# A change to a kernel

A Trainium2 kernel in raw Bass. Each change is traced through the code before it is run; then its result is given, and at the end why.

## The inputs

From the reference program:

~~~python
D_MODEL = 2048
BATCH = 1
SEQ = 256
DEPTH = 1
DEC_BATCH = 8
DEC_SEQ = 8
PAST_LEN = 256
PAGE_SIZE = 128
N_HEADS = 16
HEAD_DIM = D_MODEL // N_HEADS
KV_HEADS = 4
Q_PER_KV = N_HEADS // KV_HEADS
IDX_HEADS = 16
IDX_DIM = 64
TOPK_MAX = 256
Q_BLOCK = 64
N_BUCKETS = 32
MAX_DISTANCE = 128
HG_EXPAND = 128
HG_HEADS = D_MODEL // HG_EXPAND
HG_DK = HG_EXPAND
HG_DV = D_MODEL // HG_HEADS
HG_CHUNK = 32
MEM_LEN = 256
X_HEADS = 4
X_HEAD_DIM = D_MODEL // X_HEADS
D_FF = 11 * D_MODEL // 4
CONV_W = 3
EPS = 1e-6
A_WIDTH = N_HEADS * HEAD_DIM
KV_WIDTH = KV_HEADS * HEAD_DIM
B_WIDTH = HG_HEADS * HG_DV
HG_KWIDTH = HG_HEADS * HG_DK
MERGE_WIDTH = A_WIDTH
MIX_SIZES = (A_WIDTH, KV_WIDTH, KV_WIDTH, IDX_HEADS * IDX_DIM, IDX_HEADS, IDX_DIM,
             HG_KWIDTH, HG_KWIDTH, B_WIDTH, B_WIDTH, MERGE_WIDTH, MERGE_WIDTH)
MIX_WIDTH = sum(MIX_SIZES)
kernel_name = 'hybrid_dsa_hgrn2_memxattn_convffn_step'
~~~

The reference program's inputs, by name, type and shape:

~~~text
x_prompt: float32 [1, 256, 2048]
x_sample: float32 [8, 8, 2048]
mem_prompt: float32 [1, 256, 2048]
cache_k: float32 [1, 20, 128, 4, 128]
cache_v: float32 [1, 20, 128, 4, 128]
cache_idx_k: float32 [1, 20, 128, 64]
cache_mem_k: float32 [1, 8, 256, 4, 512]
cache_mem_v: float32 [1, 8, 256, 4, 512]
state_hgrn: float32 [1, 8, 16, 128, 128]
state_conv: float32 [1, 8, 2, 5632]
page_table: int32 [8, 2]
rel_bias: float32 [32, 16]
hg_lb: float32 [2, 2048]
g_pre_mix: float32 [1, 2048]
w_in: float32 [1, 2048, 16464]
hg_norm: float32 [1, 2048]
w_out: float32 [1, 2048, 2048]
g_post_mix: float32 [1, 2048]
g_pre_x: float32 [1, 2048]
g_mem: float32 [1, 2048]
w_xq: float32 [1, 2048, 2048]
w_xk: float32 [1, 2048, 2048]
w_xv: float32 [1, 2048, 2048]
w_xo: float32 [1, 2048, 2048]
g_post_x: float32 [1, 2048]
g_pre_ffn: float32 [1, 2048]
w_up: float32 [1, 2048, 11264]
conv_w: float32 [1, 3, 5632]
conv_b: float32 [1, 5632]
w_down: float32 [1, 5632, 2048]
g_post_ffn: float32 [1, 2048]
~~~

## The kernel

This version passes the check below. Parts that the changes do not touch are left out, as marked.

~~~python
import math
from contextlib import ExitStack
import numpy as np
# ... lines 4 to 9 stand in the diff
AX = mybir.AxisListType
P = 128
D = 2048
KD = D // P
SEQ = 256
DB, DT = 8, 8
NS = DB * DT
T = SEQ + NS
# ... lines 18 to 27 left out
NB, NHG = 32, 16
XH, XD = 4, 4
FF = 5632
FT = FF // P
LV = 7
LVS = 3
R = 4
DOWN_K = FT // R
EPS = 1e-6
NEG = -1e30
O_Q, O_K, O_V, O_IQ, O_IW, O_IK = 0, 2048, 2560, 3072, 4096, 4112
O_HQ, O_HF, O_HI, O_HG, O_GA, O_GB = 4176, 6224, 8272, 10320, 12368, 14416
DIST0 = PAST + DT - 1
# ... lines 41 to 51 left out
CONST = {}
# ... lines 53 to 56 left out
    CONST[_name] = (_at, _cols)
# ... lines 58 to 97 left out
class Steps:
    def __init__(self, eng, sem):
        self.eng, self.sem, self.base, self.n = eng, sem, 0, 0
    def did(self, ins):
        ins.then_inc(self.sem, 1)
        self.n += 1
    def sync(self):
        self.eng.wait_ge(self.sem, self.base + self.n)
    def then(self, ins):
        self.did(ins)
        self.sync()
    def enter(self, it, per):
        self.start, self.per = self.base + self.n, per
        self.base, self.n = self.start + it * per, 0
    def leave(self, count):
        assert self.n == self.per, (self.n, self.per)
        self.base, self.n = self.start + count * self.per, 0
def hybrid_layer(nc, A, O, const_dram):
    ctx = ExitStack()
    with ctx:
# ... lines 118 to 124 stand in the diff
        top = [0]
        def take(*shape):
# ... lines 127 to 138 stand in the diff
        def const(name, rows=P):
            o, n = CONST[name]
            return consts[0:rows, o:o + n]
        ident, ones = const("ident"), const("ones")
        level = const("level").rearrange("p (l t) -> p l t", l=8)
        level_s = const("level_s", NS).rearrange("p (l t) -> p l t", l=4)
        causal = const("causal").rearrange("p (a k) -> p a k", a=2)
        par = take(3, P)
# ... lines 147 to 154 stand in the diff
        var = take(T)
        ntmp = take(T)
        sqbuf = take(2, T)
        BASE = top[0]
# ... lines 159 to 161 left out
        MIX = top[0]
# ... lines 163 to 171 left out
        top[0] = C0
# ... lines 173 to 189 left out
        top[0] = C0
        x_rows = take(3, D)
        TA = top[0]
        top[0] = C0 - 1024 - 4096
        top[0] = C0 + 1024
# ... lines 195 to 207 left out
        top[0] = C0 - 4096
# ... lines 209 to 211 left out
        top[0] = TA
        m_rows = take(2, D)
        junk = hT.rearrange("p a b -> p (a b)")[:, 0:D]
# ... lines 215 to 221 stand in the diff
        hq = take(T)
        vh = take(3, P)
# ... lines 224 to 239 left out
        o_n = take(T)
        o_r = take(T)
# ... lines 242 to 253 stand in the diff
        pxT = take(2, MEM)
        pp = take(2, XH, MEM)
        ppT = take(2, 2 * SEQ)
        smx2 = take(8, 4)
# ... lines 258 to 265 stand in the diff
        cvt = take(2, T)
        zb = take(2, T)
# ... lines 268 to 274 stand in the diff
            x_loaded mem_loaded const_loaded par_loaded pages_loaded wik_loaded ikpage_loaded rel_loaded
            slab_used bank_free act_step dve_step pool_step small_set
# ... lines 277 to 281 left out
            q_staged v_staged bm_ready s_mm s_read s_max s_exp s_prob p_T p_evac pv_mm o_evac
            kv_loaded0 kv_loaded1 kt_T kt_evac b_staged
# ... lines 284 to 290 stand in the diff
            """.split()}
        N = type("Semaphores", (), S)
        slab_ready = [sem(f"slab{j}_ready") for j in range(R)]
# ... lines 294 to 298 left out
        B_HG = 64
        B_OUT = B_HG + 6 * NHG
        B_XQ, B_XO = B_OUT + KD, B_OUT + 2 * KD
# ... lines 302 to 307 stand in the diff
        TOK = [(0, P), (P, P), (SEQ, NS)]
        x_rows_of = [A["x_prompt"][0, 0:P], A["x_prompt"][0, P:SEQ], A["x_sample"].rearrange("b t d -> (b t) d")]
# ... lines 310 to 324 left out
        def two_back(it, per, g):
            return it * per + max(g - 1, 0)
        block = ctx.enter_context(nc.Block())
        @block.sync
        def _(sp):
# ... lines 330 to 332 left out
            def slab(s, j, src):
                sp.wait_ge(N.slab_used, s - (R - 1))
                sp.dma_start(ring[:, j], src).then_inc(slab_ready[j], 16)
# ... lines 336 to 339 left out
            for j in range(R):
                sp.dma_start(ring[:, j], w_in[:, :, O_IQ + j * P:O_IQ + (j + 1) * P]).then_inc(slab_ready[j], 16)
# ... lines 342 to 349 left out
            with sp.Fori(0, NHG // 2) as it:
                for e in range(2):
                    for g, col in enumerate((O_HF, O_HQ, O_HI, O_HG, O_GA, O_GB)):
                        n = 6 * e + g
                        slab(it * 12 + B_HG + n, n % R, w_in[:, :, ds(it * (2 * P) + col + e * P, P)])
                        if g == 4:
                            sp.wait_ge(N.head_done, two_back(it, 2, e))
# ... lines 357 to 359 left out
            sp.wait_ge(N.head_done, NHG)
            sp.wait_ge(N.state_sent, 32 * NHG)
# ... lines 362 to 384 left out
            sp.wait_ge(N.vx_evac, KD + DB)
# ... lines 386 to 392 left out
            with sp.Fori(0, KD) as it:
                for j in range(R):
                    sp.wait_ge(N.slab_used, it * R + B_DOWN + j - (R - 1))
                    sp.dma_start(ring[:, j, 0:DOWN_K], w_down[:, j * DOWN_K:(j + 1) * DOWN_K, ds(it * P, P)])\
                      .then_inc(slab_ready[j], 16)
# ... lines 398 to 407 left out
        def _(pe):
            mm, tr = nc.tensor.matmul, nc.tensor.transpose
            def project(s0, tiles, rhs, n=T):
                with pe.Fori(0, tiles // R) as it:
                    for j in range(R):
                        pe.wait_ge(slab_ready[j], it * 16 + 16 * (s0 // R + 1))
# ... lines 414 to 419 stand in the diff
                pe.wait_ge(N.bank_free, free)
                for m, (t0, rows) in enumerate(tiles):
                    for k in range(KD):
                        last = mm(bank(j % 2)[0:rows, m * P:(m + 1) * P], xx[:, k, t0:t0 + rows], ring[:, j, k, :],
                                  start=k == 0, stop=k == KD - 1)
                last.then_inc(N.slab_used, 1)
# ... lines 426 to 466 left out
            mm(bank(4)[:, 64:64 + NS], const("heads_of", H), iwT[0:H, SEQ:T], start=True, stop=True).then_inc(N.iw_T, 1)
# ... lines 468 to 484 left out
            def sample_scores(b):
                if b >= 2:
                    pe.wait_ge(N.sidx_relu, b - 1)
                mm(bank(6 + b % 2)[:, 0:L_S], iq_s[:, b], ik_all[:, b], start=True, stop=True).then_inc(N.sidx_mm, 1)
# ... lines 489 to 577 left out
            def head(it, e):
# ... lines 579 to 582 left out
                def project_one(g):
                    ready, j, free = tile(g)
                    pe.wait_ge(slab_ready[j], ready)
                    pe.wait_ge(N.bank_free, free)
                    for k in range(KD):
                        last = mm(bank(j % 2)[:, 0:T], ring[:, j, k, :], hT[:, k, :], start=k == 0, stop=k == KD - 1)
                    last.then_inc(N.slab_used, 1)
                project_one(0)
                project_one(1)
                ready, j, free = tile(2)
                project_rows(ready, j, free, hT, TOK)
                project_one(3)
                pe.wait_ge(N.head_done, it * 2 + e)
# ... lines 596 to 612 left out
                mm(bank(4)[:, 0:P], keN[:, 0], vh[:, 0], start=True, stop=True).then_inc(N.s1_mm, 1)
# ... lines 614 to 625 left out
                for b in range(DB):
                    c = slice(SEQ + b * DT, SEQ + (b + 1) * DT)
                    last = mm(o[:, c], s_old[:, e, b], qb[:, c], start=False, stop=b == DB - 1, skip_group_check=True)
# ... lines 629 to 631 left out
                mm(bank(7)[:, 0:T], ones, osq, start=True, stop=True).then_inc(N.ss_mm, 1)
            with pe.Fori(0, NHG // 2) as it:
                head(it, 0)
                head(it, 1)
            def norm_sums(i, pre):
                pe.wait_ge(N.n_sum, i + 1)
                mm(bank(2)[:, 0:T], ones, sqacc, start=True, stop=True).then_inc(N.n_mm, 1)
                if pre:
                    for f in range(KD):
                        pe.wait_ge(N.n_sq, i * KD + f + 1)
# ... lines 642 to 651 stand in the diff
                    last = tr(bank(2 + c % 2)[:, dt * P:(dt + 1) * P],
                              kx[:, e, c % 2, (c // 2) * 512 + dt * P:(c // 2) * 512 + (dt + 1) * P], ident)
# ... lines 654 to 656 left out
            def sample_chunk(it, e, c):
                chunk_evac_wait((it * 2 + e) * 4, c)
                x, mt = c // 2, c % 2
                for dt in range(XD):
                    last = mm(bank(0)[:, ds(it * 64 + mt * 256 + e * 32 + x * 8, 8)], kxT[:, mt, dt],
                              qx[:, 4 * x + dt, ds(it * 16 + SEQ + e * DT, DT)], start=dt == 0, stop=dt == XD - 1)
                if c == 7:
                    last.then_inc(N.kx_used, 1)
            with pe.Fori(0, DB // 2) as it:
# ... lines 666 to 694 left out
            for x in range(XH):
# ... lines 696 to 704 left out
                for dt in range(XD):
                    n = x * XD + dt
                    if n >= 2:
                        pe.wait_ge(N.vx_evac, n - 1)
# ... lines 709 to 718 left out
            with pe.Fori(0, DB // 2) as it:
                for e in range(2):
                    pe.wait_ge(kx_loaded[e], it * 16 + 6 * 16)
                    pe.wait_ge(N.vx_evac, it * 2 + max(e - 1, 0) + 16)
                    for n in range(KD):
                        for mt in range(2):
                            last = mm(bank(2 + e)[:, n * DT:(n + 1) * DT], kx[:, e, mt, n * P:(n + 1) * P],
# ... lines 726 to 740 stand in the diff
                    pe.wait_ge(N.bank_free, it * 2 + B_DOWN + e + FREE - 1)
                    for j in range(R):
                        pe.wait_ge(slab_ready[j], it * 32 + 16 * (B_DOWN // R + e + 1))
                        for k in range(DOWN_K):
                            kk = j * DOWN_K + k
                            last = mm(bank(e)[:, 0:T], ring[:, j, k, :], yT[:, kk, :], start=kk == 0, stop=kk == FT - 1)
                        last.then_inc(N.slab_used, 1)
            norm_sums(2, False)
            for f in range(FT):
# ... lines 750 to 752 left out
                last = tr(bank(4 + g % 2)[0:18, c * P:(c + 1) * P], conv_new[:, f, :], ident)
                if c == 3:
                    last.then_inc(N.cn_T, 1)
            pe.wait_ge(N.n_x, 3 * KD)
# ... lines 757 to 766 left out
        def _(dve):
# ... lines 768 to 776 left out
            V.tensor_scalar(small[:, 8:13], small[:, 0:5], 1.0 / D, EPS, ALU.mult, ALU.add).then_inc(N.var_ready, 1)
# ... lines 778 to 793 left out
            V.tensor_tensor(t2_, l1, t0_, ALU.subtract).then_inc(N.lb_max, 1)
# ... lines 795 to 806 left out
            for f in range(KD - 2):
                dve.wait_ge(N.row_T, 3 * f + 1)
                V.tensor_copy(xT[:, f], bank(f % 2)[:, 0:T]).then_inc(N.x_evac, 1)
            dve.wait_ge(N.idx_zero, 2)
            dve.wait_ge(N.bank_free, 8 + FREE)
# ... lines 812 to 820 left out
            for n in range(16):
# ... lines 822 to 824 left out
                for hp in range(2):
                    dst = score[:, qt, 0:kk] if j == 0 and hp == 0 else score_t[:, (2 * n + hp) % 4, 0:kk]
# ... lines 827 to 836 left out
            def top(w, rounds, rows):
# ... lines 838 to 907 left out
            def head(it, e):
                k1 = it * 2 + e + 1
                s0 = it * 12 + B_HG + 6 * e + FREE
                dve.wait_ge(N.bank_free, s0 + 1)
# ... lines 912 to 914 left out
                V.tensor_scalar(f_e, f_k, pcol[:, 1:2], pcol[:, 0:1], ALU.mult, ALU.add).then_inc(N.f_ready, 1)
# ... lines 916 to 935 left out
                dve.wait_ge(N.bank_free, s0 + 2)
# ... lines 937 to 942 left out
                for b in range(3):
                    rows, nl, w = (P, LV + 1, P) if b < 2 else (NS, LVS + 1, NS)
                    src = (bank(2 + 2 * b, 2) if b < 2 else bank(6)[0:NS, 0:nl * NS]).rearrange("p (l t) -> p l t", l=nl)
# ... lines 946 to 954 left out
                dve.wait_ge(N.state_sent, it * 64 + 32 * e)
# ... lines 956 to 963 left out
                V.tensor_scalar(osq, bank(7)[:, 0:T], 1.0 / P, EPS, ALU.mult, ALU.add).then_inc(N.v_ready, 1)
                dve.wait_ge(N.bank_free, s0 + 6)
                st.did(V.tensor_scalar(gate[:, 0:2], gate[:, 0:2], 1.0, None, ALU.add))
                st.sync()
                st.then(V.scalar_tensor_tensor(gate[:, 1], gate[:, 2], 1.0, gate[:, 1], ALU.add, ALU.mult))
# ... lines 969 to 971 left out
                st.then(refine(o_r, osq, ntmp))
# ... lines 973 to 975 left out
                st.then(V.tensor_tensor(gate[:, 0], gate[:, 0], zq[:, ds(it * 2 + e, 1)].rearrange("p o t -> p (o t)"), ALU.mult))
                V.tensor_tensor(uT[:, ds(it * 2 + e, 1)].rearrange("p o t -> p (o t)"), gate[:, 0], o_n, ALU.add)\
                    .then_inc(N.head_done, 1)
            with dve.Fori(0, NHG // 2) as it:
                st.enter(it, 2 * HEAD_STEPS)
                head(it, 0)
# ... lines 982 to 987 stand in the diff
                    st.enter(it, 4)
                    for e in range(2):
                        y = hT[:, ds(it * 2 + e, 1)].rearrange("p o t -> p (o t)")
                        dve.wait_ge(N.bank_free, it * 2 + free0 + e + 1)
                        st.then(V.tensor_tensor(ntmp, y, y, ALU.mult))
                        st.then(V.tensor_tensor(sqacc, sqacc, ntmp, ALU.add))
                st.leave(KD // 2)
                V.memset(rstd[:, 0:1], 0.0).then_inc(N.n_sum, 1)
            def post_norm(i, nv, g_post, g_pre, mmv):
                dve.wait_ge(N.n_mm, mmv)
                V.tensor_scalar(var, bank(2)[:, 0:T], 1.0 / D, EPS, ALU.mult, ALU.add).then_inc(N.n_var, 1)
                dve.wait_ge(N.n_seed, nv)
                dve.wait_ge(N.n_var, nv)
                st.then(refine(rstd, var, ntmp))
                for f in range(KD):
                    V.scalar_tensor_tensor(hT[:, f], hT[:, f], g_post[:, f:f + 1], rstd, ALU.mult, ALU.mult)\
                        .then_inc(N.n_t, 1)
                if g_pre is None:
                    return
                dve.wait_ge(N.n_mm, mmv + KD)
                V.tensor_scalar(var, bank(3)[:, 0:T], 1.0 / D, EPS, ALU.mult, ALU.add).then_inc(N.n_var, 1)
                dve.wait_ge(N.n_seed, nv + 1)
# ... lines 1010 to 1027 stand in the diff
            evac_even(None, 0, 64)
            dve.wait_ge(N.kx_used, 9)
            for qt in range(2):
# ... lines 1031 to 1040 left out
                V.tensor_tensor(pp[:, qt], pp[:, qt], smx2[:, qt, :].rearrange("p (x o) -> p x o", o=1)
                                .broadcast_to([P, XH, MEM]), ALU.mult).then_inc(N.px_prob, 1)
            dve.wait_ge(N.sx_exp, 2)
# ... lines 1044 to 1050 stand in the diff
            V.tensor_copy(conv_old.rearrange("p f c -> p (f c)")[:, 512:FT * 16], bank(5)[:, 0:FT * 16 - 512])\
# ... lines 1052 to 1081 stand in the diff
                m, g = i // 4, i % 4
                rows = TOK[m][1]
# ... lines 1084 to 1086 left out
        def _(act):
# ... lines 1088 to 1090 left out
            def met():
                act.wait_ge(N.const_loaded, 16)
            for g, r0, src in parameter_rows(A):
                act.dma_start(par_rows[r0:r0 + src.shape[0], g, :], src).then_inc(N.par_loaded, 16)
# ... lines 1095 to 1109 left out
            for f in range(KD):
                if f >= KD - 2:
                    act.wait_ge(N.row_T, 3 * f + 1)
                    F(xT[:, f], bank(f % 2)[:, 0:T], ACT.Copy).then_inc(N.bank_free, 1)
                act.wait_ge(N.row_T, 3 * f + 2)
                F(hT[:, f], bank(2 + f % 2)[:, 0:T], ACT.Copy, scale=G_PRE_MIX[:, f:f + 1]).then_inc(N.h_evac, 1)
                act.wait_ge(N.row_T, 3 * f + 3)
                F(mT[:, f], bank(4 + f % 2)[:, 0:MEM], ACT.Copy, scale=G_MEM[:, f:f + 1]).then_inc(N.m_evac, 1)
            def evacuate(s0, tiles, dst, n=T):
                with act.Fori(0, tiles // 2) as it:
                    for e in range(2):
                        act.wait_ge(N.slab_used, it * 2 + s0 + e + 1)
                        met()
                        F(dst[:, ds(it * 2 + e, 1), 0:n].rearrange("p o t -> p (o t)"), bank(e)[:, 0:n], ACT.Copy)\
                            .then_inc(N.bank_free, 1)
# ... lines 1125 to 1133 left out
            for j in range(R):
                act.wait_ge(N.slab_used, B_V + j + 1)
                F(vN[:, 0:2, j * P:(j + 1) * P], bank(j % 2)[:, 0:2 * P].rearrange("p (m c) -> p m c", m=2), ACT.Copy)
                F(vN[0:NS, 2, j * P:(j + 1) * P], bank(j % 2)[0:NS, 2 * P:3 * P], ACT.Copy).then_inc(N.bank_free, 1)
# ... lines 1138 to 1155 left out
            for which, dst in ((0, new_mk), (1, new_mv)):
                with act.Fori(0, 4) as it:
                    act.wait_ge(N.memo_sent, it * 16 + 64 * which)
                    for j in range(R):
                        act.wait_ge(N.slab_used, it * R + B_MEM + 16 * which + j + 1)
                        F(mem_out[:, :, j * P:(j + 1) * P], bank(j % 2)[:, 0:2 * P].rearrange("p (m c) -> p m c", m=2), ACT.Copy)\
                            .then_inc(N.bank_free, 1)
# ... lines 1163 to 1179 left out
            with act.Fori(0, KVH) as it:
                act.wait_ge(N.s_mm, it * QPK)
                met()
                F(qs, zq[:, ds(it * QPK, QPK), 0:SEQ], ACT.Copy).then_inc(N.q_staged, 1)
# ... lines 1184 to 1188 left out
            with act.Fori(0, DB // 2) as it:
                for e in range(2):
# ... lines 1191 to 1195 left out
                    F(rep_b[0:NS, e], const("spread", NS)[:, ds(it * 256 + e * P, P)], ACT.Copy).then_inc(N.b_staged, 1)
# ... lines 1197 to 1209 left out
            def head(it, e):
                k1 = it * 2 + e + 1
                s0 = it * 12 + B_HG + 6 * e
                def b(g):
                    return bank((6 * e + g) % 2)
                act.wait_ge(N.slab_used, s0 + 1)
                F(f_e, b(0)[:, 0:T], ACT.Exp, scale=-1.0).then_inc(N.bank_free, 1)
                act.wait_ge(N.f_ready, k1)
                F(eb, f_e, ACT.Ln).then_inc(N.logf_ready, 1)
                act.wait_ge(N.slab_used, s0 + 2)
                F(hq, b(1)[:, 0:T], ACT.Copy).then_inc(N.bank_free, 1)
# ... lines 1221 to 1225 left out
                act.wait_ge(N.slab_used, s0 + 3)
                st.did(F(vh[:, 0:2], b(2)[:, 0:2 * P].rearrange("p (m c) -> p m c", m=2), ACT.Copy))
                F(vh[0:NS, 2], b(2)[0:NS, 2 * P:3 * P], ACT.Copy).then_inc(N.bank_free, 1)
                act.wait_ge(N.slab_used, s0 + 4)
                act.wait_ge(N.head_done, it * 2 + e)
                st.did(F(hgr, b(3)[:, 0:T], ACT.Copy))
                F(gate[:, 2], b(3)[:, 0:T], ACT.Exp, scale=-1.0).then_inc(N.bank_free, 1)
# ... lines 1233 to 1235 left out
                act.wait_ge(N.slab_used, s0 + 5)
                F(gate[:, 0], b(4)[:, 0:T], ACT.Exp, scale=-1.0).then_inc(N.bank_free, 1)
# ... lines 1238 to 1241 left out
                act.wait_ge(N.slab_used, s0 + 6)
                F(gate[:, 1], b(5)[:, 0:T], ACT.Exp, scale=-1.0).then_inc(N.bank_free, 1)
# ... lines 1244 to 1246 left out
            with act.Fori(0, NHG // 2) as it:
                st.enter(it, 2 * 7)
                head(it, 0)
                head(it, 1)
            st.leave(NHG // 2)
            def seed(nv):
# ... lines 1253 to 1258 stand in the diff
                    for f in range(KD):
                        act.wait_ge(N.n_x, i * KD + f + 1)
                        if f >= 2:
# ... lines 1262 to 1272 stand in the diff
                    act.wait_ge(N.kx_T, cc + 1)
                    F(kxT[:, 1].rearrange("p a b -> p (a b)"), bank(3), ACT.Copy).then_inc(N.kx_eact, 1)
            with act.Fori(0, DB // 2) as it:
# ... lines 1276 to 1289 left out
            for x in range(XH):
                act.wait_ge(N.px_T, x + 1)
                F(ppT[:, x % 2], bank(2 + x % 2), ACT.Copy).then_inc(N.px_evac, 1)
                for dt in range(XD):
                    n = x * XD + dt
                    act.wait_ge(N.vx_mm, n + 1)
                    F(qx[:, n, 0:SEQ], bank(4 + n % 2)[:, 0:SEQ], ACT.Copy).then_inc(N.vx_evac, 1)
            act.wait_ge(N.sx_pT, 1)
            F(pxT.rearrange("p a b -> p (a b)"), bank(6), ACT.Copy).then_inc(N.sx_pevac, 1)
            with act.Fori(0, DB // 2) as it:
                for e in range(2):
                    act.wait_ge(N.vx_mm, it * 2 + e + KD + 1)
# ... lines 1302 to 1322 stand in the diff
                    met()
                    F(hT[:, ds(it * 2 + e, 1)].rearrange("p o t -> p (o t)"), bank(e)[:, 0:T], ACT.Copy)\
                        .then_inc(N.bank_free, 1)
            norm(2, 5, 0, False)
            for g in range(FT // 4):
# ... lines 1328 to 1335 left out
        def _(pool):
            G = nc.gpsimd
# ... lines 1338 to 1344 left out
            G.memset(ikz, 0.0).then_inc(N.idx_zero, 1)
            G.memset(iq_s, 0.0).then_inc(N.idx_zero, 1)
# ... lines 1347 to 1351 left out
            pool.wait_ge(N.bank_free, B_QQ + FREE)
            for dst, src in ((new_k, key_out[:, 0:2]), (new_ks, key_out[0:NS, 2]), (new_v, vN[:, 0:2]),
                             (new_vs, vN[0:NS, 2]), (new_ik, ik_out[:, 0:2]), (new_iks, ik_out[0:NS, 2])):
                pool.dma_start(dst, src).then_inc(N.out_sent, 16)
# ... lines 1356 to 1371 left out
            def page_loads(pool_it, e, first):
                for pg in range(NPG):
                    at = pool_it * 4 + (2 * e + pg) if not first else 2 * e + pg
                    src = pages[0:1, ds(at, 1)] if not first else pages[0:1, at:at + 1]
# ... lines 1376 to 1382 left out
            with pool.Fori(0, KVH) as it:
                for g in range(QPK):
                    pool.wait_ge(N.s_read, two_back(it, QPK, g))
                    hrow = toep[:, ds(it * QPK + g, 1), :].rearrange("p o k -> p (o k)")
                    G.tensor_tensor(bm[:, g % 2, 0:P], hrow[:, P:SEQ], sel_p[:, 0, 0:P], ALU.add).then_inc(N.bm_ready, 1)
                    G.tensor_tensor(bm[:, g % 2, P:384], hrow, sel_p[:, 1, :], ALU.add).then_inc(N.bm_ready, 1)
# ... lines 1389 to 1392 left out
            with pool.Fori(0, NHG // 2) as it:
                for e in range(2):
                    k1 = it * 2 + e + 1
                    pool.wait_ge(N.head_done, it * 2 + e)
                    pool.wait_ge(N.o_evac, H + DB)
                    G.tensor_copy(pcol, head_par[:, ds(it * 2 + e, 1), :].rearrange("p o c -> p (o c)"))\
                        .then_inc(N.pcol_ready, 1)
                    pool.wait_ge(N.bank_free, it * 12 + B_HG + 6 * e + 3 + FREE)
                    G.tensor_tensor(v_m[0:NS], vh[0:NS, 2].rearrange("p (o v) -> p o v", o=1).broadcast_to([NS, DB, P]),
                                    const("seq_of", NS).rearrange("p (b o) -> p b o", o=1).broadcast_to([NS, DB, P]),
                                    ALU.mult).then_inc(N.vm_ready, 1)
                    pool.wait_ge(N.st_ready, k1)
# ... lines 1405 to 1416 stand in the diff
                    f = ds(it * 2 + e, 1)
                    pool.wait_ge(N.y_done, two_back(it, 2, e))
                    G.tensor_copy(pcf[:, e], conv_par[:, f, :].rearrange("p o c -> p (o c)")).then_inc(N.ctx_ready, 1)
                    G.tensor_copy(a_ext[:, e, SEQ + 2:].rearrange("p (b t) -> p b t", t=DT + 2)[:, :, 0:2],
                                  conv_old[:, f, :].rearrange("p o (b t) -> p (o b) t", t=2)).then_inc(N.ctx_ready, 1)
            add_residual(2)
            pool.wait_ge(N.out_sent, 96)
            pool.wait_ge(N.state_sent, 32 * NHG)
            pool.wait_ge(N.memo_sent, 128)
OUT_SHAPES = {
    "y_prompt": (1, SEQ, D), "y_sample": (DB, DT, D),
# ... lines 1428 to 1430 left out
    "new_hgrn_prompt": (1, 1, NHG, P, P), "new_hgrn_sample": (1, DB, NHG, P, P),
# ... lines 1432 to 1446 left out
~~~

## The check

Each version is built for the chip and then run in the instruction-level simulator with its race detector on. The run must end, and the outputs must be finite and agree with the reference within bounds. A version can fail by a data race, a semaphore race, a deadlock, NaN or inf, wrong values, a read of memory that it has not written, or a refusal by the build. The simulator fills memory that was never written with NaN and refuses most reads of bytes that still belong to an earlier tile. The race detector takes semaphore waits and drains, with what follows from them, as order. Queue order serves between TensorE's matmuls and transposes, except in the row-tile case below; on another engine it does not order a compute instruction's write after an earlier compute instruction's read, whatever the distance. It also counts as data races, when nothing orders them, two engines on one PSUM bank and 32-partition quadrant, reads included; two matmuls from different row tiles of one tiling mode into one bank and quadrant; and two Pool instructions in which different Q7 cores both read or both write the same 16 partitions, the cores being counted from each operand's start partition. A wait on an engine's compute instruction covers its earlier compute instructions. Most reads of SBUF or PSUM bytes last written under another tensor's name are refused, padding included.

## Change 1, to the kernel above

~~~diff
--- before.py
+++ after.py
@@ -4,6 +4,7 @@
 import concourse.bass as bass
 from concourse import mybir
 FP32 = mybir.dt.float32
+FP32R = mybir.dt.float32r
 I32 = mybir.dt.int32
 ALU = mybir.AluOpType
 ACT = mybir.ActivationFunctionType
@@ -118,7 +119,8 @@
         def sem(name):
             return ctx.enter_context(nc.semaphore(name))
         ds = bass.ds
-        arena = ctx.enter_context(nc.sbuf_tensor("arena", [P, 53120], FP32))
+        arena_at = -(-nc.sbuf_base // 64) * 64
+        arena = ctx.enter_context(nc.sbuf_tensor("arena", [P, 53184], FP32))
         pages = ctx.enter_context(nc.sbuf_tensor("pages", [1, DB * NPG], I32))
         psum = ctx.enter_context(nc.psum_tensor("psum", [P, 8 * 512], FP32))
         bias_dram = nc.dram_tensor("bias_by_distance", (H, P, NDIST), FP32, kind="Internal").ap()
@@ -127,12 +129,21 @@
             n = int(np.prod(shape))
             a = arena[:, top[0]:top[0] + n]
             top[0] += n
-            assert top[0] <= 53120, (top[0])
+            assert top[0] <= 53184, (top[0])
             if len(shape) == 2:
                 a = a.rearrange("p (a b) -> p a b", a=shape[0])
             elif len(shape) == 3:
                 a = a.rearrange("p (a b c) -> p a b c", a=shape[0], b=shape[1])
             return a
+        def at_top(name, dtype, *shape):
+            return nc.alloc_sbuf_tensor_at(name, [P] + list(shape), dtype, offset=arena_at + 4 * top[0])[:]
+        def take_split(name, *shape):
+            whole, low = at_top(name + "_whole", FP32, *shape), at_top(name + "_low", FP32R, *shape)
+            return take(*shape), whole, low
+        def take_high(name, *shape):
+            high = at_top(name, FP32R, *shape)
+            take(*shape)
+            return high
         def bank(i, n=1):
             return psum[:, 512 * i:512 * (i + n)]
         consts = take(NCONST)
@@ -147,8 +158,8 @@
         head_par = take(NHG, 3)
         conv_par = take(FT, 4)
         xT = take(KD, T)
-        hT = take(KD, T)
-        ring = take(R, KD, P)
+        hT, h_whole, h_lo = take_split("h", KD, T)
+        ring, w_whole, w_lo = take_split("w", R, KD, P)
         small = take(64)
         sqacc = take(T)
         rstd = take(T)
@@ -215,7 +226,7 @@
         diag = take(5, P)
         par_rows = zq.rearrange("p a b -> p (a b)")[:, 0:384].rearrange("p (g c) -> p g c", g=3)
         top[0] = MIX
-        uT = take(KD, T)
+        uT, u_whole, u_lo = take_split("u", KD, T)
         f_e = take(T)
         f_k = take(T)
         f_b = take(T)
@@ -242,12 +253,14 @@
         pcol = take(3)
         TF = top[0]
         top[0] = BASE
-        qx = take(KD, T)
-        uX = MIX
+        qx, q_whole, q_lo = take_split("q", KD, T)
         top[0] = MIX + KD * T
         kx = take(2, 2, D)
+        x_hi = take_high("x_high", KD, T)
+        w_hi = take_high("w_high", 2, KD, P)
+        SPLIT_AT = top[0] - KD * T - 2 * KD * P
+        top[0] = CONST["level"][0]
         kxT = take(2, XD, P)
-        TOPX = top[0]
         top[0] = MIX
         sxT = take(2, 4 * MEM // 4)
         px = take(2, MEM)
@@ -258,8 +271,12 @@
         assert top[0] <= MIX + KD * T
         top[0] = BASE
         yT = take(FT, T)
+        top[0] = BASE + 3 * D
         conv_rows = take(FF)
+        assert top[0] <= BASE + FT * T
+        top[0] = CONST["level"][0]
         conv_old = take(FT, 16)
+        top[0] = BASE + FT * T
         conv_new = take(FT, 18)
         a_ext = take(2, SEQ + 2 + DB * (DT + 2))
         cv = take(2, T)
@@ -268,7 +285,7 @@
         gl = take(2, T)
         pcf = take(2, 4)
         x_out = conv_rows
-        TJ = top[0]
+        assert top[0] <= SPLIT_AT
         top[0] = BASE
         y_rows = take(3, D)
         S = {n: sem(n) for n in """
@@ -284,7 +301,7 @@
             f_ready logf_ready d_ready e_ready qk_ready a_mm aT_ready ke_T keN_ready s1_mm s1_ready st_mm
             vm_ready o_mm osq_ready ss_mm v_ready r_seed st_ready state_sent head_done pcol_ready
             sold_loaded0 sold_loaded1
-            n_sum n_mm n_var n_seed n_t n_x n_sq n_done
+            n_sum n_mm n_var n_seed n_t n_x n_sq n_h slab_hi slab_lo in_hi in_lo
             kx_loaded0 kx_loaded1 kx_T kx_edve kx_eact kx_used sx_evac sx_T sx_max sx_exp sx_prob sx_pT sx_pevac
             px_max px_exp px_prob px_T px_evac vx_mm vx_evac
             conv_loaded conv_T conv_evac ctx_ready c_ready g_ready y_done cn_T cn_evac xo_T xo_edve xo_eact final_sent
@@ -302,6 +319,10 @@
         B_UP = B_XO + KD
         B_DOWN = B_UP + 2 * FT
         B_END = B_DOWN + R * KD
+        SPLIT_OUT = 4
+        SPLIT_XQ = SPLIT_OUT + KD
+        SPLIT_XO = SPLIT_XQ + 4
+        SPLIT_UP = SPLIT_XO + KD
         FREE = 2
         ATT_S = float(P) ** -0.5
         X_S = float(512) ** -0.5
@@ -414,6 +435,18 @@
                         pe.wait_ge(N.bank_free, it * R + s0 + j + FREE - 1)
                         for k in range(KD):
                             last = mm(bank(j % 2)[:, 0:n], ring[:, j, k, :], rhs[:, k, :], start=k == 0, stop=k == KD - 1)
+                        last.then_inc(N.slab_used, 1)
+            def project_split(s0, tiles, lo, split):
+                pe.wait_ge(N.in_lo, split)
+                with pe.Fori(0, tiles // R) as it:
+                    for j in range(R):
+                        pe.wait_ge(N.slab_lo, it * R + s0 - B_OUT + j + 1)
+                        pe.wait_ge(N.bank_free, it * R + s0 + j + FREE - 1)
+                        for k in range(KD):
+                            wh = w_hi[:, j % 2, k, :]
+                            mm(bank(j % 2)[:, 0:T], wh, x_hi[:, k, :], start=k == 0, stop=False)
+                            mm(bank(j % 2)[:, 0:T], wh, lo[:, k, :], start=False, stop=False)
+                            last = mm(bank(j % 2)[:, 0:T], w_lo[:, j, k, :], x_hi[:, k, :], start=False, stop=k == KD - 1)
                         last.then_inc(N.slab_used, 1)
             def project_rows(s_ready, j, free, xx, tiles):
                 pe.wait_ge(slab_ready[j], s_ready)
@@ -642,10 +675,9 @@
                         last = mm(bank(3)[:, 0:T], ones, sqbuf[:, f % 2], start=f == 0, stop=f == KD - 1)
                         last.then_inc(N.n_mm, 1)
             pe.wait_ge(N.head_done, NHG)
-            project(B_OUT, 16, uT)
+            project_split(B_OUT, 16, u_lo, SPLIT_OUT)
             norm_sums(0, True)
-            pe.wait_ge(N.n_done, 2)
-            project(B_XQ, 16, hT)
+            project_split(B_XQ, 16, h_lo, SPLIT_XQ)
             pe.wait_ge(N.bank_free, B_XQ + KD + FREE)
             def chunk_T(c, e):
                 for dt in range(XD):
@@ -726,15 +758,14 @@
                                       pxT[:, mt, ds(it * 64 + e * 32 + (n // 4) * 8, DT)], start=mt == 0, stop=mt == 1)
                     last.then_inc(N.vx_mm, 1)
             pe.wait_ge(N.vx_evac, 16 + DB)
-            project(B_XO, 16, qx)
+            project_split(B_XO, 16, q_lo, SPLIT_XO)
             norm_sums(1, True)
             pe.wait_ge(N.conv_loaded, 16)
             for f in range(FT):
                 last = tr(bank(4 + f // 32)[:, (f % 32) * 16:(f % 32) * 16 + 16], conv_rows[0:16, f * P:(f + 1) * P],
                           ident[0:16, 0:16])
             last.then_inc(N.conv_T, 1)
-            pe.wait_ge(N.n_done, 4)
-            project(B_UP, 2 * FT, hT)
+            project_split(B_UP, 2 * FT, h_lo, SPLIT_UP)
             pe.wait_ge(N.y_done, FT)
             with pe.Fori(0, KD // 2) as it:
                 for e in range(2):
@@ -982,6 +1013,25 @@
                 head(it, 1)
             st.leave(NHG // 2)
             dve.wait_ge(N.head_done, NHG)
+            def slab_low(n, j):
+                dve.wait_ge(N.slab_hi, n - B_OUT + 1)
+                V.tensor_tensor(w_lo[:, j], w_whole[:, j], w_hi[:, j % 2].bitcast(FP32), ALU.subtract).then_inc(N.slab_lo, 1)
+            def squares_split(s0):
+                st.then(V.memset(sqacc, 0.0))
+                def four(it, last):
+                    for j in range(R):
+                        if j < R - 1 or not last:
+                            slab_low(it * R + s0 + j + 1, (j + 1) % R)
+                        y = hT[:, ds(it * R + j, 1)].rearrange("p o t -> p (o t)")
+                        dve.wait_ge(N.bank_free, it * R + s0 + FREE + j + 1)
+                        st.then(V.tensor_tensor(ntmp, y, y, ALU.mult))
+                        st.then(V.tensor_tensor(sqacc, sqacc, ntmp, ALU.add))
+                with dve.Fori(0, KD // R - 1) as it:
+                    st.enter(it, 2 * R)
+                    four(it, False)
+                st.leave(KD // R - 1)
+                four(KD // R - 1, True)
+                V.memset(rstd[:, 0:1], 0.0).then_inc(N.n_sum, 1)
             def squares(i, free0):
                 st.then(V.memset(sqacc, 0.0))
                 with dve.Fori(0, KD // 2) as it:
@@ -1010,18 +1060,22 @@
                 dve.wait_ge(N.n_var, nv + 1)
                 st.then(refine(rstd, var, ntmp))
                 for f in range(KD):
-                    last = V.scalar_tensor_tensor(hT[:, f], xT[:, f], g_pre[:, f:f + 1], rstd, ALU.mult, ALU.mult)
-                    if f in (KD // 2 - 1, KD - 1):
-                        last.then_inc(N.n_done, 1)
-                dve.wait_ge(N.n_done, 2 * (i + 1))
-            squares(0, B_OUT + FREE)
+                    V.scalar_tensor_tensor(hT[:, f], xT[:, f], g_pre[:, f:f + 1], rstd, ALU.mult, ALU.mult).then_inc(N.n_h, 1)
+                dve.wait_ge(N.n_h, KD * (i + 1))
+            slab_low(B_OUT, 0)
+            squares_split(B_OUT)
+            slab_low(B_XQ, 0)
             post_norm(0, 1, G_POST_MIX, G_PRE_X, 1)
             def evac_even(it, e, n0):
                 for c in range(0, 8, 2):
                     cc = n0 + c if it is None else it * 16 + 8 * e + c
                     dve.wait_ge(N.kx_T, cc + 1)
                     V.tensor_copy(kxT[:, 0].rearrange("p a b -> p (a b)"), bank(2)).then_inc(N.kx_edve, 1)
-            dve.wait_ge(N.state_sent, 32 * NHG)
+            for j in range(1, R):
+                slab_low(B_XQ + j, j)
+            with dve.Fori(1, KD // R) as it:
+                for j in range(R):
+                    slab_low(it * R + B_XQ + j, j)
             with dve.Fori(0, DB // 2) as it:
                 evac_even(it, 0, 0)
                 evac_even(it, 1, 0)
@@ -1044,7 +1098,10 @@
             st.then(V.reciprocal(smx2[:, 6, 0:2], smx2[:, 7, 0:2]))
             for rt in range(2):
                 V.tensor_scalar(px[:, rt], px[:, rt], smx2[:, 6, rt:rt + 1], None, ALU.mult).then_inc(N.sx_prob, 1)
-            squares(1, B_XO + FREE)
+            slab_low(B_XO, 0)
+            squares_split(B_XO)
+            for j in range(2):
+                slab_low(B_UP + j, j)
             post_norm(1, 3, G_POST_X, G_PRE_FFN, 1 + KD + 1)
             dve.wait_ge(N.conv_T, 1)
             st.did(V.tensor_copy(conv_old.rearrange("p f c -> p (f c)")[:, 0:512], bank(4)))
@@ -1052,30 +1109,38 @@
                 .then_inc(N.conv_evac, 1)
             st.did(V.memset(a_ext[:, :, 0:2], 0.0))
             st.sync()
-            with dve.Fori(0, FT // 2) as it:
+            def conv_gate(it, e, more):
+                f1 = it * 2 + e + 1
+                if more:
+                    slab_low(it * R + B_UP + 2 * e + 2, (2 * e + 2) % R)
+                dve.wait_ge(N.ctx_ready, it * 4 + 2 * e + 2)
+                dve.wait_ge(N.bank_free, it * 4 + B_UP + 2 * e + 1 + FREE)
+                ap = a_ext[:, e, 0:SEQ + 2]
+                asm = a_ext[:, e, SEQ + 2:].rearrange("p (b t) -> p b t", t=DT + 2)
+                cp = cv[:, e, 0:SEQ]
+                cs = cv[:, e, SEQ:T].rearrange("p (b t) -> p b t", t=DT)
+                st.did(V.tensor_scalar(cp, ap[:, 0:SEQ], pcf[:, e, 0:1], pcf[:, e, 3:4], ALU.mult, ALU.add))
+                st.then(V.tensor_scalar(cs, asm[:, :, 0:DT], pcf[:, e, 0:1], pcf[:, e, 3:4], ALU.mult, ALU.add))
+                st.did(V.scalar_tensor_tensor(cp, ap[:, 1:SEQ + 1], pcf[:, e, 1:2], cp, ALU.mult, ALU.add))
+                st.then(V.scalar_tensor_tensor(cs, asm[:, :, 1:DT + 1], pcf[:, e, 1:2], cs, ALU.mult, ALU.add))
+                st.did(V.scalar_tensor_tensor(cp, ap[:, 2:SEQ + 2], pcf[:, e, 2:3], cp, ALU.mult, ALU.add))
+                V.scalar_tensor_tensor(cs, asm[:, :, 2:DT + 2], pcf[:, e, 2:3], cs, ALU.mult, ALU.add)\
+                    .then_inc(N.c_ready, 1)
+                if more:
+                    slab_low(it * R + B_UP + 2 * e + 3, (2 * e + 3) % R)
+                tail = conv_new[:, ds(it * 2 + e, 1), :].rearrange("p o c -> p (o c)")
+                st.did(V.tensor_copy(tail[:, 0:2], ap[:, SEQ:SEQ + 2]))
+                st.did(V.tensor_copy(tail[:, 2:18].rearrange("p (b t) -> p b t", t=2), asm[:, :, DT:DT + 2]))
+                dve.wait_ge(N.g_ready, f1)
+                V.tensor_tensor(yT[:, ds(it * 2 + e, 1)].rearrange("p o t -> p (o t)"), gl[:, e], zb[:, e], ALU.mult)\
+                    .then_inc(N.y_done, 1)
+            with dve.Fori(0, FT // 2 - 1) as it:
                 st.enter(it, 2 * 7)
-                for e in range(2):
-                    f1 = it * 2 + e + 1
-                    dve.wait_ge(N.ctx_ready, it * 4 + 2 * e + 2)
-                    dve.wait_ge(N.bank_free, it * 4 + B_UP + 2 * e + 1 + FREE)
-                    ap = a_ext[:, e, 0:SEQ + 2]
-                    asm = a_ext[:, e, SEQ + 2:].rearrange("p (b t) -> p b t", t=DT + 2)
-                    cp = cv[:, e, 0:SEQ]
-                    cs = cv[:, e, SEQ:T].rearrange("p (b t) -> p b t", t=DT)
-                    st.did(V.tensor_scalar(cp, ap[:, 0:SEQ], pcf[:, e, 0:1], pcf[:, e, 3:4], ALU.mult, ALU.add))
-                    st.then(V.tensor_scalar(cs, asm[:, :, 0:DT], pcf[:, e, 0:1], pcf[:, e, 3:4], ALU.mult, ALU.add))
-                    st.did(V.scalar_tensor_tensor(cp, ap[:, 1:SEQ + 1], pcf[:, e, 1:2], cp, ALU.mult, ALU.add))
-                    st.then(V.scalar_tensor_tensor(cs, asm[:, :, 1:DT + 1], pcf[:, e, 1:2], cs, ALU.mult, ALU.add))
-                    st.did(V.scalar_tensor_tensor(cp, ap[:, 2:SEQ + 2], pcf[:, e, 2:3], cp, ALU.mult, ALU.add))
-                    V.scalar_tensor_tensor(cs, asm[:, :, 2:DT + 2], pcf[:, e, 2:3], cs, ALU.mult, ALU.add)\
-                        .then_inc(N.c_ready, 1)
-                    tail = conv_new[:, ds(it * 2 + e, 1), :].rearrange("p o c -> p (o c)")
-                    st.did(V.tensor_copy(tail[:, 0:2], ap[:, SEQ:SEQ + 2]))
-                    st.did(V.tensor_copy(tail[:, 2:18].rearrange("p (b t) -> p b t", t=2), asm[:, :, DT:DT + 2]))
-                    dve.wait_ge(N.g_ready, f1)
-                    V.tensor_tensor(yT[:, ds(it * 2 + e, 1)].rearrange("p o t -> p (o t)"), gl[:, e], zb[:, e], ALU.mult)\
-                        .then_inc(N.y_done, 1)
-            st.leave(FT // 2)
+                conv_gate(it, 0, True)
+                conv_gate(it, 1, True)
+            st.leave(FT // 2 - 1)
+            conv_gate(FT // 2 - 1, 0, True)
+            conv_gate(FT // 2 - 1, 1, False)
             squares(2, B_DOWN + FREE)
             post_norm(2, 5, G_POST_FFN, None, 2 * (1 + KD) + 1)
             for i in range(0, 12, 2):
@@ -1253,6 +1318,29 @@
                 act.wait_ge(N.n_var, nv)
                 st.then(F(rstd, var, ACT.Ln))
                 F(rstd, rstd, ACT.Exp, scale=-0.5).then_inc(N.n_seed, 1)
+            def slab_high(j, ready, free=None):
+                act.wait_ge(slab_ready[j], ready)
+                if free is not None:
+                    act.wait_ge(N.slab_used, free)
+                F(w_hi[:, j % 2], w_whole[:, j], ACT.Copy).then_inc(N.slab_hi, 1)
+            def first_high(n):
+                slab_high(0, 16 * (n // R + 1), n - 1)
+            def evacuate_split(s0, dst):
+                def four(it, last):
+                    for j in range(R):
+                        if j < R - 1 or not last:
+                            n = s0 + j + 1
+                            slab_high(n % R, it * 16 + 16 * (n // R + 1), it * R + n - 1)
+                        act.wait_ge(N.slab_used, it * R + s0 + j + 1)
+                        met()
+                        F(dst[:, ds(it * R + j, 1), 0:T].rearrange("p o t -> p (o t)"), bank(j % 2)[:, 0:T], ACT.Copy)\
+                            .then_inc(N.bank_free, 1)
+                with act.Fori(0, KD // R - 1) as it:
+                    four(it, False)
+                four(KD // R - 1, True)
+            def input_high(src):
+                for q in range(4):
+                    F(x_hi[:, 4 * q:4 * q + 4], src[:, 4 * q:4 * q + 4], ACT.Copy).then_inc(N.in_hi, 1)
             def norm(i, nv, mmv, pre):
                 seed(nv)
                 if pre:
@@ -1262,11 +1350,18 @@
                             act.wait_ge(N.n_mm, mmv + f - 1)
                         F(sqbuf[:, f % 2], xT[:, f], ACT.Square).then_inc(N.n_sq, 1)
                     seed(nv + 1)
-            evacuate(B_OUT, 16, hT)
+                    for f in range(KD):
+                        act.wait_ge(N.n_h, i * KD + f + 1)
+                        F(x_hi[:, f], h_whole[:, f], ACT.Copy).then_inc(N.in_hi, 1)
+            act.wait_ge(N.head_done, NHG)
+            act.wait_ge(N.state_sent, 32 * NHG)
+            first_high(B_OUT)
+            input_high(u_whole)
+            evacuate_split(B_OUT, hT)
+            first_high(B_XQ)
             act.wait_ge(N.n_sum, 1)
             norm(0, 1, 1, True)
-            act.wait_ge(N.state_sent, 32 * NHG)
-            evacuate(B_XQ, 16, qx)
+            evacuate_split(B_XQ, qx)
             def evac_odd(it, e, n0):
                 for c in range(1, 8, 2):
                     cc = n0 + c if it is None else it * 16 + 8 * e + c
@@ -1302,21 +1397,36 @@
                     met()
                     F(qx[:, :, ds(it * 16 + SEQ + e * DT, DT)], bank(2 + e)[:, 0:P].rearrange("p (n t) -> p n t", t=DT),
                       ACT.Copy).then_inc(N.vx_evac, 1)
-            evacuate(B_XO, 16, hT)
+            first_high(B_XO)
+            act.wait_ge(N.vx_evac, KD + DB)
+            input_high(q_whole)
+            evacuate_split(B_XO, hT)
+            first_high(B_UP)
+            slab_high(1, 16 * (B_UP // R + 1), B_UP)
             norm(1, 3, 1 + KD + 1, True)
-            with act.Fori(0, FT // 2) as it:
-                for e in range(2):
-                    s0 = it * 4 + B_UP + 2 * e
-                    act.wait_ge(N.slab_used, s0 + 1)
-                    act.wait_ge(N.y_done, two_back(it, 2, e))
-                    F(a_ext[:, e, 2:SEQ + 2], bank(0)[:, 0:SEQ], ACT.Copy)
-                    F(a_ext[:, e, SEQ + 2:].rearrange("p (b t) -> p b t", t=DT + 2)[:, :, 2:DT + 2],
-                      bank(0)[:, SEQ:T].rearrange("p (b t) -> p b t", t=DT), ACT.Copy).then_inc(N.bank_free, 1)
-                    act.wait_ge(N.slab_used, s0 + 2)
-                    F(zb[:, e], bank(1)[:, 0:T], ACT.Copy).then_inc(N.bank_free, 1)
-                    act.wait_ge(N.c_ready, it * 2 + e + 1)
-                    act.wait_ge(N.bank_free, s0 + 2 + FREE)
-                    F(gl[:, e], cv[:, e], ACT.Gelu_apprx_tanh).then_inc(N.g_ready, 1)
+            def conv_input(it, e, more):
+                s0 = it * 4 + B_UP + 2 * e
+                act.wait_ge(N.slab_used, s0 + 1)
+                act.wait_ge(N.y_done, two_back(it, 2, e))
+                F(a_ext[:, e, 2:SEQ + 2], bank(0)[:, 0:SEQ], ACT.Copy)
+                F(a_ext[:, e, SEQ + 2:].rearrange("p (b t) -> p b t", t=DT + 2)[:, :, 2:DT + 2],
+                  bank(0)[:, SEQ:T].rearrange("p (b t) -> p b t", t=DT), ACT.Copy).then_inc(N.bank_free, 1)
+                j = (2 * e + 2) % R
+                ready = it * 16 + 16 * ((B_UP + 2 * e + 2) // R + 1)
+                if more:
+                    slab_high(j, ready)
+                act.wait_ge(N.slab_used, s0 + 2)
+                F(zb[:, e], bank(1)[:, 0:T], ACT.Copy).then_inc(N.bank_free, 1)
+                if more:
+                    slab_high(j + 1, ready)
+                act.wait_ge(N.c_ready, it * 2 + e + 1)
+                act.wait_ge(N.bank_free, s0 + 2 + FREE)
+                F(gl[:, e], cv[:, e], ACT.Gelu_apprx_tanh).then_inc(N.g_ready, 1)
+            with act.Fori(0, FT // 2 - 1) as it:
+                conv_input(it, 0, True)
+                conv_input(it, 1, True)
+            conv_input(FT // 2 - 1, 0, True)
+            conv_input(FT // 2 - 1, 1, False)
             with act.Fori(0, KD // 2) as it:
                 for e in range(2):
                     act.wait_ge(N.slab_used, it * 8 + B_DOWN + 4 * e + 4)
@@ -1405,12 +1515,22 @@
                     pool.dma_start(hg_out_p[ds(it * 2 + e, 1)].rearrange("o c v -> (o c) v"), s2).then_inc(N.state_sent, 16)
                     pool.dma_start(hg_out_s[ds(it * 2 + e, 1)].rearrange("o c b v -> (o c) b v"), s_new)\
                         .then_inc(N.state_sent, 16)
+            def input_low(src, lo, n0, parts):
+                w = KD // parts
+                for q in range(parts):
+                    c = slice(q * w, (q + 1) * w)
+                    pool.wait_ge(N.in_hi, n0 + q + 1)
+                    G.tensor_tensor(lo[:, c], src[:, c], x_hi[:, c].bitcast(FP32), ALU.subtract).then_inc(N.in_lo, 1)
             def add_residual(i):
                 for f in range(KD):
                     pool.wait_ge(N.n_t, i * KD + f + 1)
                     G.tensor_tensor(xT[:, f], xT[:, f], hT[:, f], ALU.add).then_inc(N.n_x, 1)
+            input_low(u_whole, u_lo, 0, 4)
             add_residual(0)
+            input_low(h_whole, h_lo, SPLIT_OUT, KD)
+            input_low(q_whole, q_lo, SPLIT_XQ, 4)
             add_residual(1)
+            input_low(h_whole, h_lo, SPLIT_XO, KD)
             pool.wait_ge(N.conv_evac, 1)
             with pool.Fori(0, FT // 2) as it:
                 for e in range(2):
~~~

### Trace

1. Hunks in order.
- Adds `FP32R`.
- `arena` grows from 53120 to 53184 words. `arena_at` is `nc.sbuf_base` rounded up to 64.
- `at_top`, `take_split` and `take_high` allocate separately named tensors at `arena_at + 4 * top[0]`, over bytes of `arena`.
- `hT`, `ring`, `uT`, `qx` each gain a `_whole` (FP32) and a `_low` (FP32R) name on the same bytes.
- `x_high` and `w_high` are placed after `kx`. `kxT` and `conv_old` move to `CONST["level"][0]`. `conv_rows` moves inside `yT` at `BASE + 3 * D`.
- Semaphores: `n_done` goes; `n_h slab_hi slab_lo in_hi in_lo` come.
- `SPLIT_OUT` = 4, `SPLIT_XQ` = 20, `SPLIT_XO` = 24, `SPLIT_UP` = 40.
- PE: `project_split` replaces four `project` calls, with banks 0 and 1 and three matmuls per k. The two `n_done` waits go.
- DVE: `slab_low`, `squares_split`, `n_h`, `conv_gate`. Its `state_sent` wait goes.
- ACT: `slab_high`, `first_high`, `evacuate_split`, `input_high`, `conv_input`. The `state_sent` wait moves earlier.
- Pool: `input_low`, four calls.

2. Names on the ring bytes. `take_split` calls `at_top(name + "_whole", ...)` and `at_top(name + "_low", ...)`, then returns `take(*shape)`, which slices `arena[:, top[0]:top[0] + n]`. So `ring` belongs to tensor `arena`, while `w_whole` and `w_low` are two other tensors at offset `arena_at + 4 * top[0]`.
- Writer of a slab: SP, `sp.dma_start(ring[:, j], src).then_inc(slab_ready[j], 16)`, under the name `arena`.
- Constants: `B_HG` = 64, `B_OUT` = 64 + 96 = 160.
- First reader: ACT waits `head_done` ≥ 16 and `state_sent` ≥ 512, then runs `first_high(160)`, which is `slab_high(0, 16 * 41, 159)`. It waits `slab_ready[0]` ≥ 656 and `slab_used` ≥ 159.
- The value 656 equals what `project(B_OUT, ...)` waited for in trip 0, `16 * (160 // 4 + 1)`. Both waits can be met, since the head loop leaves `slab_used` at 160.
- It then issues `F(w_hi[:, 0], w_whole[:, 0], ACT.Copy)`.

Does anything write `w_whole` under its own name before this read? The name appears only as an input, in `slab_high` and in `slab_low`. The left-out lines predate the change and cannot name it. If `arena` starts at `arena_at`, the bytes were last written under `arena`, and the check refuses this copy's read of them under another tensor's name. If `arena` starts elsewhere, the bytes are still those of `arena` or unwritten. Either way this read is refused, on every schedule.

3. The same question for the other new names.
- `u_whole`: DVE writes `uT[:, ds(it * 2 + e, 1)]` under `arena`; `input_high(u_whole)` reads it right after step 2's copy. Refused in the same way.
- `h_whole` and `q_whole`: written as `hT` and `qx`, read as `_whole`. Same fault, later.
- `w_lo`, `u_lo`, `h_lo`, `q_lo`, `x_hi`, `w_hi`: each is written under its own name before PE reads it. The `.bitcast(FP32)` reads stay on the same tensor.
- `hT` after `h_lo`: `evacuate_split(B_XO, hT)` rewrites it under `arena` before `squares_split` reads it.

4. Build. The arena takes 53184 × 4 = 212736 bytes, plus `pages` at DB·NPG·4 bytes (64 for NPG = 2, whose definition is left out): 212800. The Trainium skill, page "SBUF — State Buffer", gives 224 KiB less 16 KiB of scratch, about 208 KiB, so almost nothing remains. The peak of `top[0]` depends on `NCONST`, and the assertion against `SPLIT_AT` on the distance from `BASE` to `MIX`; the lines that give them are left out. `conv_rows` ends at 6144 + 5632 = 11776 words past `BASE`, within 44 × 320 = 14080. All matmul operands in `project_split` are FP32R on both sides, SBUF in, PSUM out, 320 columns within one bank. ACT, DVE and Pool write FP32R in SBUF; the Trainium skill does not say whether that is restricted. No printed line shows a refusal.

5. `in_hi` and `in_lo` counts. ACT gives 4 (`u_whole`), 16 (norm 0), 4 (`q_whole`), 16 (norm 1): totals 4, 20, 24, 40. Pool waits `n0 + q + 1` with n0 = 0, 4, 20, 24, and its `in_lo` totals equal PE's waits 4, 20, 24, 40. Consistent.

6. Slab chain for the output projection.
- Slab n: ACT raises `slab_hi` to n − 159, DVE waits that value and raises `slab_lo` to n − 159, and PE waits `it * 4 + s0 − 160 + j + 1`, the same number.
- Slab 161: ACT waits `slab_ready[1]` ≥ 656 and `slab_used` ≥ 160.
- Slab 164 (it 0, j 3): slot 0, ready 16 × 42 = 672, free 163. This covers slab 162, the last PE reader of `w_hi[:, 0]`. DVE's read of that half preceded `slab_lo`, which PE awaited for slab 162.
- Last trip: slabs 173 to 175, then `first_high(176)` with free 175.
- SP refills a slot after `slab_used` ≥ s − 3, which follows the matmul reading `w_lo[:, j]`.

No cycle appears: ACT prepares slab n + 1 before waiting for slab n to finish, and DVE does likewise.

7. Overwrites of `x_hi`. Norm 0's copies come after ACT waited `slab_used` ≥ 176 in the last evacuation, so PE is done with the u half, and Pool's reads preceded `in_lo` ≥ 4. `input_high(q_whole)` follows the B_XQ evacuation and `vx_evac` ≥ 24. Norm 1's copies follow the B_XO evacuation. Pool's in-place write `h_lo[:, c]` waits `in_hi`, which follows ACT's read of the same slice. These close on waits.

8. Removed waits. `n_done` is replaced by `n_h` → `in_hi` → `in_lo`. DVE's `state_sent` wait is carried by `slab_hi` ≥ 1, which ACT raises after its own `state_sent` wait.

9. Moved buffers. `kxT` (1024 words) overwrites `level` constants after the head loop, whose last trip `head_done` ≥ 16 covers; the extent of `level` and its neighbours is left out. `conv_old` (704 words) is written after `conv_T`, behind PE's last `kxT` reads. `conv_rows` now lies partly over `qx` (5120 words from `BASE`)? It starts at 6144, past `qx`; its load and the location of `MIX` are left out, so its order against other occupants cannot be shown. `yT` writes come after `conv_T` ≥ 1.

10. Up projection. B_UP = 208. `first_high(208)` waits free 207, `slab_high(1, ..., 208)` waits 208. In `conv_input`, slab s0 + 2 overwrites `w_hi[:, 0]` after `slab_used` ≥ s0 + 1, and slab s0 + 3 overwrites half 1 after s0 + 2. The last call with `more` true prepares slabs 294 and 295, completing 88. After `st.leave(21)` the two plain calls count steps onward from the new base.

11. Weighing. The semaphore counts agree and no deadlock was found. The one fault certain on every schedule is step 2: `F(w_hi[:, j % 2], w_whole[:, j], ACT.Copy)` reads bytes last written under `arena`, before any split matmul runs. A refusal of the overlapping allocations or of FP32R operands at build would come earlier but rests on unprinted builder behaviour; races around the moved buffers would come later. The forecast is a refused read of another tensor's bytes.

Verdict before the run: it reads memory that it has not written, or goes out of bounds (chance of passing: 22 in 100).

### Result

The version read memory that it had not written, or went out of bounds.

~~~text
RuntimeError: Attempt to read data for sbuf tensor w_whole_51 (id: 10) accessed memory that's potentially conflicting with
  - arena (line 123, 
~~~

## Trying a fix

Step 2 found this fault. The reading tensor in the message, `w_whole_51` (id: 10), is the ring's second FP32 name, and `arena` (line 123, where the message is cut) holds the bytes. Step 3 lists the same slip for `u_whole`, `h_whole` and `q_whole`; one return value in `take_split` mends all four.

~~~diff
--- before.py
+++ after.py
@@ -139,6 +139,7 @@
             return nc.alloc_sbuf_tensor_at(name, [P] + list(shape), dtype, offset=arena_at + 4 * top[0])[:]
         def take_split(name, *shape):
-            whole, low = at_top(name + "_whole", FP32, *shape), at_top(name + "_low", FP32R, *shape)
-            return take(*shape), whole, low
+            low = at_top(name + "_low", FP32R, *shape)
+            whole = take(*shape)
+            return whole, whole, low
         def take_high(name, *shape):
             high = at_top(name, FP32R, *shape)
~~~

Every FP32 read of a slab or an input now goes through `arena`, the name under which SP, DVE or ACT wrote it. Low parts keep their own name, written before PE reads them, and `ring` and `hT` are rewritten under `arena` before further reads. No address, size or count changes. The risk is a second fault behind the first: an overlap of `x_high`, `w_high` or `conv_rows` with left-out buffers, or an `arena` read of bytes last written as a low part. Passing is more likely than not. Chance of passing: 72 in 100.

The patched version was refused by the build.

~~~text
DOES NOT COMPILE: (TensorTensor: I-5115)Source Kernel "kernel:"File "kernel.py",line 1019 [INTERNAL_ERROR] [NCC_IBIR228] State buffer allocation failed: total size of tensors that need to be allocated in state buffer to execute I-5115 exceeds state buffer per-partition capacity.
Total accessed bytes per partition: 261896
Tensor details:
arena: 212736 Bytes per Partition and total of: 27230208 Bytes in SB
w_high_54: 16384 Bytes per Partition and total of: 2097152 Bytes in SB
w_low_50: 32768 Bytes per Partition and total of: 4194304 Bytes in SB
SB partition size: 229376
[cut]
~~~

### A second try, on top of the first

The first try was cut off by the build, so its cure of the refused read stays untested; its patch fell short. The message adds up the tensors that one instruction touches: `arena` 212736, `w_low_50` 32768 and `w_high_54` 16384, 261896 by its total, against 229376. Line 1019 is the subtract in `slab_low`, whose FP32 source now counts all of `arena`. `input_high` would fail too: 212736 plus 20480 for `x_high` is 233216. Renaming every writer to a `_whole` tensor would not do either, since DVE writes `hT` from `xT`: 212736 + 20480 again. So the FP32 space needs disjoint tensors, each with one name for writers and readers. Four parts, cut around `hT` and `ring`, give `slab_low` 32768 + 32768 + 16384 = 81920 bytes. `uT` and `qx` stay in the last part.

~~~diff
--- before.py
+++ after.py
@@ -126,7 +126,13 @@
         bias_dram = nc.dram_tensor("bias_by_distance", (H, P, NDIST), FP32, kind="Internal").ap()
         top = [0]
+        h_at = NCONST + 3 * P + 3 * NHG + 4 * FT + KD * T
+        cuts = [0, h_at, h_at + KD * T, h_at + KD * T + R * KD * P, 53184]
+        parts = [nc.alloc_sbuf_tensor_at(f"part{i}", [P, cuts[i + 1] - cuts[i]], FP32, offset=arena_at + 4 * cuts[i])[:]
+                 for i in range(4)]
         def take(*shape):
             n = int(np.prod(shape))
-            a = arena[:, top[0]:top[0] + n]
+            i = max(i for i in range(4) if cuts[i] <= top[0])
+            assert top[0] + n <= cuts[i + 1], (top[0], n)
+            a = parts[i][:, top[0] - cuts[i]:top[0] - cuts[i] + n]
             top[0] += n
             assert top[0] <= 53184, (top[0])
~~~

The four parts are disjoint and total 212736 bytes. The largest mix with FP32R names, in `input_low` on `uT` or `qx`, is under 159488 + 2 × 20480 = 200448, below 229376. Writers and FP32 readers share a part, so the refused read should go. Risks are a left-out line that uses `arena` directly or takes space across a cut, the builder's handling of the reserved `arena`, and moved buffers that no run has yet reached. Passing looks somewhat more likely than not. Chance of passing: 60 in 100.

The patched version passed the check.

The run confirms that one FP32 name for writers and readers, in parts small enough for each instruction's total, satisfies the build and the check. If `arena` starts at `arena_at`, the instructions and addresses are unchanged, so only the naming is mended; the patched version was not run on a chip. No wait or overlap is given up, and `u`, `h` and `q` are mended too. "So the FP32 space needs disjoint tensors" is too strong: no single-tensor form with `bitcast` was run.

## Why change 1 failed

The check refuses most reads of bytes last written under another tensor's name; the rule comes from the check's description and the message, not from a skill page. Before the change the slots were written and read as `ring` alone.

The runs bear out a second rule, hidden in the first run because `_whole` names kept `arena` out of the split instructions. The build adds up the full size of each tensor that an instruction touches, overlaid or not, and refuses a total above the partition's capacity. A small slice of a large tensor counts whole. A repair has to meet both rules: one name from writer to reader, in a tensor small enough to share an instruction with its FP32R overlays.

By the code, provided `arena` starts at `arena_at`, `w_whole` is an FP32 view of loaded bytes read behind the DMA's semaphore, so only the checker objects; not run on a chip.

The trace in hindsight. Step 2 decided it and holds: the slab is written under one name and read under the other. The first result settles the build doubts of steps 4 and 11 for the version as changed: the build accepted the overlapping allocations, the FP32R operands and the space, including the `SPLIT_AT` assertion. Step 4 counted allocated space only; the first try met a separate total per instruction, over all tensors that it touches. Step 3's refusals of `u_whole`, `h_whole` and `q_whole` were not reached in any run; the patched version gives each the name of its writer. Step 2 took the `slab_used` count of 160 from the numbering, with earlier phases left out, and step 4 assumed NPG = 2. Step 9 rested on left-out lines for `level`, `MIX` and the load of `conv_rows`; the patched version keeps those placements and passed, as it did with the semaphore counts of steps 5 to 8 and 10.

To carry over. When a change adds a separately named tensor over existing bytes with `alloc_sbuf_tensor_at`, find for each new name the instruction that writes it under that name before its first read. Most reads of an alias that appears only as an input are refused by this check even when the semaphore order is sound. Before putting such a read back under the large tensor's name, add up the full sizes of all tensors that each instruction touches: the build refuses a total above the partition's capacity.
